# A change to a kernel

A Trainium2 kernel in raw Bass. Each change is traced through the code before it is run; then its result is given, and at the end why.

## The inputs

From the reference program:

~~~python
D_MODEL = 1024
BATCH = 1
SEQ = 512
DEPTH = 1
PLE_DIM = 256
D_RG = D_MODEL // 2
RG_BLOCKS = 8
RG_BLOCK = D_RG // RG_BLOCKS
CONV_WIDTH = 4
RG_C = 8.0
D_HG = D_MODEL // 2
HG_HEAD_DIM = 128
HG_HEADS = D_HG // HG_HEAD_DIM
HG_CHUNK = 64
D_MIX = D_RG + D_HG
D_IN = 2 * D_RG + 4 * D_HG
EPS = 1e-6
DEPTH_2 = 4
CTX_LEN = 256
GRID_W = 64
N_MIXERS = 3
N_CONV_LAYERS = (DEPTH_2 + 2) // N_MIXERS
N_RWKV_LAYERS = (DEPTH_2 + 1) // N_MIXERS
N_ATTN_LAYERS = DEPTH_2 // N_MIXERS
CONV_WIDTH_2 = 31
RWKV_HEAD = 64
RWKV_HEADS = D_MODEL // RWKV_HEAD
DECAY_LORA = 64
ICLR_LORA = 64
ATTN_HEAD = 128
ATTN_Q_HEADS = D_MODEL // 64
ATTN_KV_HEADS = ATTN_Q_HEADS // 2
ATTN_GROUP = ATTN_Q_HEADS // ATTN_KV_HEADS
ATTN_QW = ATTN_Q_HEADS * ATTN_HEAD
ATTN_KVW = ATTN_KV_HEADS * ATTN_HEAD
Q_BLOCK = 128
ROPE_THETA = 10000.0
AXIS_DIM = ATTN_HEAD // 2
NORM_EPS = 1e-6
LN_EPS = 1e-5
GN_EPS = 64e-5
_drawn_inputs = setup_inputs
def setup_inputs(seed=0):
    out = dict(first_inputs(seed))
    for name, value in second_inputs(seed + 1).items():
        if name != "x":
            out[name + "_2"] = value
    return out
def setup_inputs(seed=0):
    import zlib
    import numpy as np
    out = dict(_drawn_inputs(seed))
    spreads = {}
    factors = {'conv_b': 2.735,
     'rg_ba': 8.0,
     'rg_bx': 6.442,
     'hg_lb': 8.0,
     'ple_norm_w': 2.824,
     'b_ple_gate': 2.79,
     'norm_g_2': 2.88,
     'conv_db_2': 4.808,
     'conv_ln_g_2': 5.447,
     'conv_ln_b_2': 6.332,
     'rwkv_w1_2': 8.0,
     'rwkv_w2_2': 8.0,
     'rwkv_a0_2': 3.354,
     'rwkv_a1_2': 2.955,
     'rwkv_a2_2': 2.873,
     'rwkv_ln_g_2': 8.0,
     'rwkv_ln_b_2': 8.0,
     'attn_q_g_2': 8.0,
     'attn_k_g_2': 8.0,
     'final_g_2': 2.864}
    for name, (base, spread) in spreads.items():
        noise = np.random.default_rng([zlib.crc32(name.encode()), seed]).standard_normal(out[name].shape)
        drawn = base * np.exp(spread * noise) if base else spread * noise
        out[name] = jnp.asarray(drawn.astype(out[name].dtype))
    for name, factor in factors.items():
        out[name] = (out[name] * factor).astype(out[name].dtype)
    return out
~~~

## The kernel

This version passes the check below. Parts that the changes do not touch are left out, as marked.

~~~python
from contextlib import ExitStack
import numpy as np
import concourse.bass as bass
from concourse import mybir
P = 128
D = 1024
DT = D // P
TX, TC = 512, 256
TT = TX + TC
CH = 64
NCX, NCC = TX // CH, TC // CH
NSTEP = NCX + NCC
NPAIR = 8
NU = 2 * NSTEP
SLOTS = 4
# ... lines 16 to 20 left out
PAD = TAPS // 2
# ... lines 22 to 78 left out
def weight_plan():
    plan, start = [], {}
    def stage(name, body, mods=None):
# ... lines 82 to 94 left out
    lora = [[(f"lora_{n}1", 0, 0), (f"lora_{n}2", 0, 0)] for n in "wa"]
# ... lines 96 to 105 left out
PLAN, START = weight_plan()
# ... lines 107 to 114 left out
class Ring:
    def __init__(self, ready, parted, direct_done, mod_done):
        self.ready = ready
# ... lines 118 to 123 left out
    def supply(self, sp, ring, weights, upto):
        upto = min(upto, NB)
        while self.issued < upto:
            b = self.issued
            if b < SLOTS:
                sp.dma_start(ring[:, b, :], weights[b, :, :]).then_inc(self.ready[b], 16)
                self.issued += 1
                continue
            n, sl = 0, range(SLOTS)
# ... lines 133 to 136 left out
            if n > 1:
                with sp.Fori(0, n) as i:
                    for s in sl:
                        sem, value = self.freed(b - SLOTS + s)
                        sp.wait_ge(sem, i * (ORDER[b + s] - ORDER[b - SLOTS + s]) + value)
                        sp.dma_start(ring[:, s, :], weights[bass.ds(i * SLOTS + (b + s), 1), :, :]
                                     .rearrange("a p n -> (a p) n")).then_inc(self.ready[s], 16)
                self.issued += n * SLOTS
                continue
            sem, value = self.freed(b - SLOTS)
            sp.wait_ge(sem, value)
            sp.dma_start(ring[:, b % SLOTS, :], weights[b, :, :]).then_inc(self.ready[b % SLOTS], 16)
            self.issued += 1
    def landed(self, eng, b):
        eng.wait_ge(self.ready[b % SLOTS], 16 * (b // SLOTS + 1))
# ... lines 152 to 160 left out
class Chain:
    def __init__(self, sem):
        self.sem, self.n, self.base = sem, 0, 0
    def inc(self, ins):
        self.n += 1
        ins.then_inc(self.sem, 1)
    def wait(self, eng):
        eng.wait_ge(self.sem, self.base + self.n)
# ... lines 169 to 171 left out
def two_blocks(nc, xT, pT, ctxT, vectors, consts, rope, weights, outT):
    ctx = ExitStack()
    names = [0]
    def sem(name):
        names[0] += 1
        return ctx.enter_context(nc.semaphore(f"{name}_{names[0]}"))
# ... lines 178 to 181 left out
    with ctx:
        X = ap(sb("stream", [P, DT, TT]))
        RINGT = ap(sb("ring", [P, SLOTS, DT * P]))
# ... lines 185 to 193 left out
        PS = ap(ctx.enter_context(nc.psum_tensor("ps", [P, 4096], F32)))
        rwkv_dram = nc.dram_tensor("rwkv_spill", [DT, 8, P, TT], F32, kind="Internal").ap()
        y_dram = nc.dram_tensor("y_spill", [DT, P, TT], F32, kind="Internal").ap()
        x_dram = nc.dram_tensor("x_spill", [P, DT * TT], F32, kind="Internal").ap()
        ring_ready = [sem(f"ring_ready{s}") for s in range(SLOTS)]
        blocks_done = sem("blocks_done")
        rounded, parted, direct_done, mod_done = sem("rounded"), sem("parted"), sem("direct_done"), sem("mod_done")
        spread_c, cb_ready = sem("spread_c"), sem("cb_ready")
        loads = sem("loads")
        stores = sem("stores")
        R = Ring(ring_ready, parted, direct_done, mod_done)
        dve_chain = Chain(sem("dve_chain"))
        act_chain = Chain(sem("act_chain"))
        pool_chain = Chain(sem("pool_chain"))
# ... lines 208 to 214 left out
        def memory(name, split, room=ROOM, width=TT):
# ... lines 216 to 292 left out
        def mods_finished(v, layer):
            v.wait_ge(mod_done, ORDER[PLAN.index(("mod_w_2", layer, 23))] + 1)
# ... lines 295 to 304 left out
        def round_block(a, upto):
            while done["round"] < upto:
# ... lines 307 to 310 left out
                act(PARTS["W"][:, j % 2, 0, :], RINGT[:, s, :], ACT.Copy).then_inc(rounded, 1)
# ... lines 312 to 320 left out
        def part_block_vector(v, upto):
            while done["part"] < upto:
# ... lines 323 to 325 left out
                vtt(PARTS["W"][:, j % 2, 1, :], RINGT[:, s, :], PARTS["W"][:, j % 2, 0, :].bitcast(F32), ALU.subtract).then_inc(parted, 1)
                done["part"] += 1
        def tile_product(pe, o, width, area=None, start=True, stop=True, fresh=None, used=None):
# ... lines 329 to 342 left out
        def split_tiles(src, width, limit, area=None):
            base = next_use("split", len(src))
            Hh, Hl = (PARTS["H"][:, e] for e in range(2)) if area is None else area
            with nc.Block() as block:
                @block.scalar
                def _(a):
                    for k, x_ in enumerate(src):
                        act(Hh[:, k, 0:width], x_[:, 0:width], ACT.Copy).then_inc(split_hi, 1)
                    round_block(a, limit)
                @block.vector
                def _(v):
                    for k, x_ in enumerate(src):
                        v.wait_ge(split_hi, base + k + 1)
                        vtt(Hl[:, k, 0:width], x_[:, 0:width], Hh[:, k, 0:width].bitcast(F32), ALU.subtract)
                @block.gpsimd
                def _(g):
                    part_block(g, limit)
# ... lines 360 to 363 left out
        sq_ready, sq_used, in_scaled, in_hi, split_hi, split_low, freed_add = (
            sem(n) for n in ("sq_ready", "sq_used", "in_scaled", "in_hi", "split_hi", "split_low", "freed_add"))
# ... lines 366 to 368 left out
        def norm_stats(src, width, ones_name, scale, eps, rstd, sq, psum):
            n = len(src)
            base = next_use("norm", n)
            with nc.Block() as block:
                @block.scalar
                def _(a):
                    a.preload_act_table_set(LN_EXP)
                    for k in range(n):
                        if k >= 2:
                            a.wait_ge(sq_used, base + k - 1)
                        act(sq[k % 2], src[k], ACT.Square).then_inc(sq_ready, 1)
                    a.wait_ge(sq_used, base + n)
                    alink(act(rstd, psum[:, 0:width], ACT.Ln, scale=scale, bias=EPSC[eps]))
                    alink(act(rstd, rstd, ACT.Exp, scale=-0.5))
                @block.tensor
                def _(pe):
                    for k in range(n):
                        pe.wait_ge(sq_ready, base + k + 1)
                        product(psum, C(ones_name), sq[k % 2], width, k == 0, k == n - 1).then_inc(sq_used, 1)
        RSTD = PS[:, 6 * 512:6 * 512 + TT]
        class Sums:
# ... lines 390 to 393 left out
            def square(self, a, m):
# ... lines 395 to 397 left out
                act(self.acc if m == 0 else self.sq[m % 2], X[:, m, 0:self.width], ACT.Square).then_inc(sq_ready, 1)
            def add(self, v, m):
# ... lines 400 to 402 left out
                vtt(self.acc, self.acc, self.sq[m % 2], ALU.add).then_inc(sq_used, 1)
            def total(self, pe):
                pe.wait_ge(sq_used, self.base + DT - 1)
                product(self.psum, C("ones"), self.acc, self.width, True, True).then_inc(sq_used, 1)
# ... lines 407 to 411 left out
        def layer_input(layer, T_, width, limit, more_gain=None):
# ... lines 413 to 415 left out
            base, base_hi, base_low = (next_use(n, len(tiles)) for n in ("scaled", "hi", "low"))
            def vector(v):
# ... lines 418 to 420 left out
                for n in range(len(tiles) + 2):
                    if n < len(tiles):
                        k, a, b, c = tiles[n]
                        stt(T_[:, k, a:b], X[:, k, a:b], GA[:, k, c:c + 1], RSTD[:, a:b]).then_inc(in_scaled, 1)
                    if n >= 2:
                        k, a, b, c = tiles[n - 2]
                        v.wait_ge(in_hi, base_hi + n - 1)
                        stt(Hl[:, k, a:b], T_[:, k, a:b], MODL[:, layer, k, c:c + 1], Hh[:, k, a:b].bitcast(F32),
                            ALU.add, ALU.subtract).then_inc(split_low, 1)
            def scalar(a_):
                round_block(a_, limit)
                for n, (k, a, b, c) in enumerate(tiles):
                    a_.wait_ge(in_scaled, base + n + 1)
# ... lines 434 to 438 left out
        with nc.Block() as block:
            @block.sync
            def _(sp):
                sp.dma_start(VEC, vectors).then_inc(loads, 16)
                sp.dma_start(X[:, :, 0:TX], xT.rearrange("(k p) t -> p k t", p=P)).then_inc(loads, 16)
                sp.dma_start(CON, consts).then_inc(loads, 16)
                sp.dma_start(X[:, :, TX:TT], ctxT.rearrange("(k p) t -> p k t", p=P)).then_inc(loads, 16)
                R.supply(sp, RINGT, weights, SLOTS)
            @block.scalar
            def _(a):
                a.wait_ge(loads, 64)
                act(SC[:, :, 0], V("c_2", 0, 8), ACT.Silu)
                alink(act(SC[:, :, 1], V("c_ctx_2", 0, 8), ACT.Silu))
            @block.gpsimd
            def _(g):
                for n, e in enumerate((EPS, LN_EPS, GN_EPS, 1e-12)):
                    nc.gpsimd.memset(TINY[:, n:n + 1], e)
                plink(nc.gpsimd.memset(TINY[:, 4:5], 1.0))
        with nc.Block() as block:
            t0, t1, t2, t3 = (TINY[:, 32 + 4 * n:36 + 4 * n] for n in range(4))
            e_ready, e_asked = sem("e_ready"), sem("e_asked")
# ... lines 460 to 489 left out
            def _(a):
                a.wait_ge(e_asked, 1)
                act(TINY[:, 56:60], t1, ACT.Exp, scale=-1.0).then_inc(e_ready, 1)
                act(TINY[:, 60:68], TINY[:, 48:56], ACT.Exp).then_inc(e_ready, 1)
        take = carve()
        RAW = take(20, TX)
        VTOK = take(4, 512)
        XAP = take(4, TX + 4)
        XC, RG, IG, AG = (take(4, TX) for _ in range(4))
# ... lines 499 to 501 left out
        sq, RST = RG.rearrange("p a b -> p (a b)")[:, 0:2 * TX].rearrange("p (a b) -> p a b", a=2), XC[:, 0, :]
# ... lines 503 to 506 left out
            def _(v):
                for k in range(DT):
                    stt(NORM1[:, k, :], X[:, k, 0:TX], V("norm_mix_w", k), RST)
                dlink(nc.vector.memset(XAP[:, :, 0:3], 0.0))
# ... lines 511 to 523 left out
        (bank_free, v_turned, v_read, xc_ready, gates_done, rg_done, tanh_ready, root_asked, root_ready, ln_ready, bc_ready,
         eb_ready, db_ready, ed_ready, q_ready, qk_ready, sc_done, sc_masked, kt_done, kt_read, ds_done, st_ready, o_done,
         osq_ready, osum, rst_ready) = (sem(n) for n in (
# ... lines 527 to 530 left out
        with nc.Block() as block:
            @block.sync
            def _(sp):
                R.supply(sp, RINGT, weights, START["out1"] + SLOTS)
# ... lines 535 to 699 left out
            def _(g):
                part_block(g, 26)
            @block.scalar
            def _(a):
# ... lines 704 to 737 left out
                for n in range(24):
                    round_block(a, n + 3)
                    if n == 1:
                        act(RGW, RINGT[:, R.take_direct(a), :], ACT.Copy).then_inc(direct_done, 1)
# ... lines 742 to 777 left out
                        a.wait_ge(bank_free, 12)
                        act(Q, Q, ACT.Silu).then_inc(q_ready, 1)
                head_output(2)
                head_output(3)
# ... lines 782 to 797 stand in the diff
            base = next_use("add", len(halves) * DT)
            limit = PSTART[stage] + DT + ahead
            S = Sums(width, *sums, lambda m: (freed_add, base + len(halves) * (m + 1)))
# ... lines 801 to 806 stand in the diff
                    if split:
                        round_block(a, PSTART[stage] + 2)
                        split[0](a, base_hi, base_low)
                    a.preload_act_table_set(LN_EXP)
                    for m in range(DT):
                        round_block(a, min(PSTART[stage] + m + 3, limit))
                        if m >= 1:
                            S.square(a, m - 1)
                    round_block(a, limit)
                    S.square(a, DT - 1)
                    S.root(a)
                @block.gpsimd
                def _(g):
                    part_block(g, limit)
                @block.tensor
                def _(pe):
                    if mods:
                        mods[0](pe)
                    for m in range(DT):
                        if m >= 2:
                            pe.wait_ge(freed_add, base + len(halves) * (m - 1))
                        tile_product(pe, PS[:, (m % 2) * 1024:(m % 2) * 1024 + width], width,
                                     fresh=(split_low, base_low, 1) if split and m == 0 else None)
                    S.total(pe)
                @block.vector
                def _(v):
                    if split:
                        split[1](v, base_hi, base_low)
                    if mods:
                        mods[1](v)
# ... lines 837 to 842 stand in the diff
                            if gate is None:
                                vtt(X[:, m, a:b], p, X[:, m, a:b], ALU.add).then_inc(freed_add, 1)
                            else:
                                stt(X[:, m, a:b], p, gate(m, c), X[:, m, a:b], ALU.mult, ALU.add).then_inc(freed_add, 1)
                        if m >= 2:
                            S.add(v, m - 1)
                    S.add(v, DT - 1)
        CB = ST2.rearrange("p a b -> p (a b)").rearrange("p (v n) -> p v n", v=2)
        JUNK = SF.rearrange("p a b -> p (a b)").rearrange("p (v n) -> p v n", v=2)
        CB_PS = PS[:, 2048:4096].rearrange("p (v n) -> p v n", v=2)
# ... lines 853 to 860 left out
        add_products("out1", TX, None, split=plain_split([XC[:, k, :] for k in range(4)] + [O[:, k, :] for k in range(4)], TX),
                     mods=(lambda pe: spread_conditions(pe, CB_PS, (0, 1)), keep_conditions, two_mods),
                     sums=([RAW[:, 0, :], RAW[:, 1, :]], RAW[:, 2, :]))
# ... lines 864 to 868 left out
        sq, csq = take(2, TX), take(2, TC)
        acc, acc_w, cacc = take(TX), take(TX), take(TC)
        W2 = TINY[:, 72:80]
        x_final, w_summed, r1_ready, r2_asked = (sem(n) for n in ("x_final", "w_summed", "r1_ready", "r2_asked"))
        g_read, p_done, p_added = sem("g_read"), sem("p_done"), sem("p_added")
        base_scaled, base_hi, base_low = (next_use(n, DT) for n in ("scaled", "hi", "low"))
        base_csq = next_use("norm", DT)
        S = Sums(TX, [sq[:, 0, :], sq[:, 1, :]], acc, lambda m: (x_final, m + 1))
        S1, S2 = RSTD[:, 0:TX], PS[:, 4 * 512:4 * 512 + TX]
        with nc.Block() as block:
            @block.sync
            def _(sp):
                sp.dma_start(PE_, pT.rearrange("(k p) t -> p k t", p=P)).then_inc(loads, 16)
                R.supply(sp, RINGT, weights, START["conv0"] + SLOTS)
            @block.tensor
            def _(pe):
                for m in range(DT):
# ... lines 886 to 889 left out
                    if m == 0:
                        pe.wait_ge(loads, 80)
# ... lines 892 to 905 left out
            def _(g):
                part_block(g, PSTART["gate1"] + DT)
            @block.scalar
            def _(a):
                round_block(a, PSTART["gate1"] + 2)
                for k in range(DT):
                    a.wait_ge(in_scaled, base_scaled + k + 1)
                    act(PARTS["H"][:, 0, k, :], H[:, k, :], ACT.Copy).then_inc(in_hi, 1)
                for half in range(2):
                    act(WP[:, half, :], RINGT[:, R.take_direct(a), :], ACT.Copy).then_inc(direct_done, 1)
                for m in range(DT):
                    if m >= 2:
                        a.wait_ge(sq_used, base_csq + m - 1)
                    act(cacc if m == 0 else csq[:, m % 2, :], X[:, m, TX:TT], ACT.Square).then_inc(sq_ready, 1)
# ... lines 920 to 935 left out
            def _(v):
                for k in range(DT + 2):
                    if k < DT:
                        stt(H[:, k, :], X[:, k, 0:TX], V("ple_norm_w", k), RSTD[:, 0:TX]).then_inc(in_scaled, 1)
                    if k >= 2:
                        v.wait_ge(in_hi, base_hi + k - 1)
# ... lines 942 to 944 left out
                def weighted(m):
                    if m >= 1:
                        v.wait_ge(w_summed, m)
                        stt(acc_w, sq[:, m % 2, :], W2[:, m:m + 1], acc_w, ALU.mult, ALU.add).then_inc(w_summed, 1)
                        S.add(v, m)
                    else:
                        v.wait_ge(sq_ready, S.base + 1)
                        vts(acc_w, acc, W2[:, 0:1]).then_inc(w_summed, 1)
# ... lines 953 to 958 left out
                for m in range(DT):
# ... lines 960 to 966 left out
                    vtt(X[:, m, 0:TX], X[:, m, 0:TX], GT[:, m, :], ALU.add).then_inc(x_final, 1)
# ... lines 968 to 979 left out
        z_summed, centred, z_scaled, silued, gated_ = (sem(n) for n in ("z_summed", "centred", "z_scaled", "silued", "gated_"))
        conv_sems = tuple(sem(n) for n in ("a_read", "b_read", "gate_read", "pe_taps", "taps_added", "padded"))
        def conv_layer(layer, j_, width):
# ... lines 983 to 986 left out
            YP = take(2, YW)
# ... lines 988 to 990 left out
            sq = sa
            RST = take(TT)
# ... lines 993 to 996 left out
            stage = f"conv{j_}"
# ... lines 998 to 1000 left out
            s_free, diag_ready = sem("s_free"), sem("diag_ready")
# ... lines 1002 to 1025 left out
            def vector_taps(v, m, s):
                for j in range(cut[s], cut[s + 1]):
                    t, n = dve_taps[j]
                    a, b, y = pieces[n]
                    src = YP[:, m % 2, y + t - PAD:y + t - PAD + b - a]
# ... lines 1031 to 1034 left out
                    else:
                        behind = 0 if dve_taps[j - 1][1] == n else 1
                        v.wait_ge(dve_chain.sem, dve_chain.base + dve_chain.n - behind)
# ... lines 1038 to 1043 left out
            with nc.Block() as block:
                @block.sync
                def _(sp):
                    R.supply(sp, RINGT, weights, START[f"convout{j_}"] + SLOTS)
                @block.tensor
                def _(pe):
                    for m in range(DT):
                        for part, read in enumerate((a_read, b_read, g_read)):
                            if m >= 1:
                                pe.wait_ge(read, past + m)
                            tile_product(pe, PS[:, part * 1024:part * 1024 + width], width,
                                         fresh=input_fresh if m == 0 and part == 0 else None)
                            if m >= 1:
                                tensor_taps(pe, m - 1, part)
                    for s in range(3):
                        tensor_taps(pe, DT - 1, s)
                    if j_ == 0:
                        for n in range(MODS_IN1, 24):
                            mod_block(pe, n)
                    pe.wait_ge(a_read, past + DT)
                    for k in range(DT):
                        pe.wait_ge(taps_added, past + k + 1)
                        last = product(PS, C("ones"), Z[:, k, :], width, k == 0, k == DT - 1)
                    last.then_inc(z_summed, 1)
# ... lines 1068 to 1093 left out
                def _(g):
                    part_block(g, PSTART[stage] + 2)
                    nc.gpsimd.memset(YP, 0.0).then_inc(padded, 1)
                @block.vector
                def _(v):
# ... lines 1099 to 1103 left out
                    for m in range(DT):
# ... lines 1105 to 1110 left out
                        part_block_vector(v, PSTART[stage] + min(3 * m + 4, 3 * DT))
# ... lines 1112 to 1121 left out
                    part_block_vector(v, PSTART[stage] + 3 * DT + 2)
            base_centred, base_sq = next_use("scaled", DT), next_use("norm", DT)
            VAR = PS[:, 1024:1024 + width]
            with nc.Block() as block:
                @block.tensor
                def _(pe):
                    for k in range(DT):
                        pe.wait_ge(sq_ready, base_sq + k + 1)
                        product(VAR, C("ones"), sq[:, k % 2, 0:width], width, k == 0, k == DT - 1).then_inc(sq_used, 1)
                @block.scalar
                def _(a):
                    a.wait_ge(z_summed, j_ + 1)
                    act(ME[:, 0:width], PS[:, 0:width], ACT.Copy, scale=1.0 / D).then_inc(centred, 1)
                    a.preload_act_table_set(LN_EXP)
                    for k in range(DT):
                        a.wait_ge(in_scaled, base_centred + k + 1)
                        if k >= 2:
                            a.wait_ge(sq_used, base_sq + k - 1)
                        act(sq[:, k % 2, 0:width], Z[:, k, 0:width], ACT.Square).then_inc(sq_ready, 1)
                    a.wait_ge(sq_used, base_sq + DT)
                    alink(act(RST[:, 0:width], VAR, ACT.Ln, scale=1.0 / D, bias=EPSC[LN_EPS]))
                    alink(act(RST[:, 0:width], RST[:, 0:width], ACT.Exp, scale=-0.5))
                @block.vector
                def _(v):
                    if j_ == 0:
                        mod_bias(1, MODS_IN1)
                    v.wait_ge(centred, j_ + 1)
                    for k in range(DT):
                        vtt(Z[:, k, 0:width], Z[:, k, 0:width], ME[:, 0:width], ALU.subtract).then_inc(in_scaled, 1)
            Hh, Hl = PARTS["H"][:, 0], PARTS["H"][:, 1]
            def silu_and_high(a, base, base_low):
                for k in range(DT + 1):
# ... lines 1154 to 1157 left out
                    if k >= 1:
                        a.wait_ge(gated_, DT * j_ + k)
                        act(Hh[:, k - 1, 0:width], Z[:, k - 1, 0:width], ACT.Copy).then_inc(split_hi, 1)
            def gate_and_low(v, base, base_low):
                for k in range(DT + 2):
# ... lines 1163 to 1167 left out
                    if k >= 2:
                        v.wait_ge(split_hi, base + k - 1)
                        vtt(Hl[:, k - 2, 0:width], Z[:, k - 2, 0:width], Hh[:, k - 2, 0:width].bitcast(F32), ALU.subtract).then_inc(split_low, 1)
            add_products(f"convout{j_}", width, lambda m, c: MODL[:, layer, 16 + m, c:c + 1],
                         2 if j_ == 0 else 0, split=(silu_and_high, gate_and_low),
                         sums=([sa[:, n, 0:width] for n in range(2)], sb_[:, 0, 0:width]))
# ... lines 1174 to 1179 left out
        NSTG = 3
        STG = take(NSTG, TT)
# ... lines 1182 to 1184 left out
        CB_PS = PS[:, 6 * 512:8 * 512].rearrange("p (o n) -> p o n", o=1)
# ... lines 1186 to 1188 left out
        RST = RSTD
        groups = [(0, [("r", 0, m) for m in range(DT)]), (1, [("lora", 0, 0)]), (2, [("k", 1, m) for m in range(DT)]),
                  (4, [("lora", 1, 0)]), (3, [("v", 2, m) for m in range(DT)]), (5, [("g", 3, m) for m in range(DT)])]
        through = [sum(len(g[1]) for g in groups[:e]) for e in range(len(groups) + 1)]
        seq = []
        for _mu, prods in groups:
            seq += prods
            if prods[0][0] == "lora":
                seq += [("wa"[prods[0][1]], d, m) for m in range(DT) for d in range(2)]
        l_ready, hi_ready, h_split, h_used, ev = (sem(n) for n in ("l_ready", "hi_ready", "h_split", "h_used", "ev"))
        second_done = [sem(f"second_done{d}") for d in range(2)]
        base_scaled, base_shifted = next_use("scaled", 2 * DT), next_use("hi", 2 * DT)
# ... lines 1201 to 1210 stand in the diff
                    for a, b, c in HALF:
                        stt(LF[:, k, a:b], XX[:, k, a:b], V("rwkv_mu_2", mu * DT + k),
                            HP[:, k, hoff[c]:hoff[c] + b - a], ALU.mult, ALU.add).then_inc(l_ready, 1)
                def low_part(n, k):
                    v.wait_ge(hi_ready, DT * n + k + 1)
                    vtt(PARTS["H"][:, 1, k, :], LF[:, k, :], PARTS["H"][:, 0, k, :].bitcast(F32), ALU.subtract).then_inc(h_split, 1)
                def scaled_input(k):
                    for a, b, c in HALF:
                        stt(HP[:, k, hoff[c]:hoff[c] + b - a], X[:, k, a:b], GA[:, k, c:c + 1], RST[:, a:b]).then_inc(in_scaled, 1)
                def neighbours(k):
# ... lines 1221 to 1224 left out
                    for a, b, c in HALF:
                        n, o = b - a, hoff[c]
                        v.wait_ge(dve_chain.sem, dve_chain.base + dve_chain.n - 1)
# ... lines 1228 to 1242 left out
                for n in range(1, len(groups)):
# ... lines 1244 to 1250 left out
                        for m in range(12):
                            mod_rows(v, CB, JUNK, (0, 1))
                    for k in range(DT):
                        low_part(n, k)
# ... lines 1255 to 1260 stand in the diff
                def area():
                    return PS[:, (n % 3) * 1024:(n % 3) * 1024 + TT]
                for e, (_mu, prods) in enumerate(groups):
                    for kind, q, m in prods:
# ... lines 1265 to 1272 left out
                    if prods[0][0] == "lora":
                        q = prods[0][1]
                        s = R.take_direct(pe)
                        pe.wait_ge(ev, n)
                        for m in range(DT):
                            for d in range(2):
                                pe.wait_ge(ev, n - 2)
                                product(area(), RINGT[d * 64:d * 64 + 64, s, m * P:m * P + P], (TW, TA)[q][d * 64:d * 64 + 64, :],
# ... lines 1281 to 1288 left out
            def _(g):
                part_block(g, limit)
            @block.scalar
            def _(a):
# ... lines 1293 to 1300 left out
                def shift(k):
                    for j, (p, q, c) in enumerate(HALF):
                        a.wait_ge(in_scaled, base_scaled + 2 * k + j + 1)
# ... lines 1304 to 1312 left out
                for n, (kind, q, m) in enumerate(seq):
# ... lines 1314 to 1321 left out
                    else:
                        a.wait_ge(second_done[q], DT * "wa".index(kind) + m + 1)
                    src = PS[:, (n % 3) * 1024:(n % 3) * 1024 + TT]
                    if kind == "lora":
                        act((TW, TA)[q], src, (ACT.Tanh, ACT.Copy)[q]).then_inc(ev, 1)
                        continue
                    sl = stored % NSTG
                    if stored >= NSTG:
                        a.wait_ge(slot_stored[sl], 16 * (stored // NSTG))
                    stored += 1
                    if kind in "wa":
                        ins = act(STG[:, sl, :], src, ACT.Sigmoid, bias=V({"w": "rwkv_w0_2", "a": "rwkv_a0_2"}[kind], q * DT + m))
                        at = (4 if kind == "w" else 6) + q
                    else:
                        ins = act(STG[:, sl, :], src, ACT.Silu if kind == "g" else ACT.Copy)
                        at = q
# ... lines 1338 to 1353 stand in the diff
        HALFC = NSTEP // 2
        NLV = 5
        NCHAIN = NSTEP - 2
        XX = take(8, HALFC, 2, 2, CH)
# ... lines 1358 to 1375 left out
        IN = X.rearrange("p k t -> p (k t)").rearrange("p (q t) -> p q t", q=8)
        DECAY = float(np.exp(-0.5))
        HS = (slice(0, 64), slice(64, 128))
        NUNIT = 2 * NPAIR
# ... lines 1380 to 1410 left out
        def fill_unit(name, p):
# ... lines 1412 to 1421 left out
            return i // 2 if 0 <= i // 2 < NPAIR else None
# ... lines 1423 to 1426 left out
        for p in range(FIRST, LAST):
            for name, e in FILLS:
                w = fill_unit(name, p)
                if w is not None:
                    n = len(bank_of)
                    bank_of[name, w, e] = (n % NFB, n // NFB + 1)
        fill_done = [sem(f"fill_done{b}") for b in range(NFB)]
        fill_read = [sem(f"fill_read{b}") for b in range(NFB)]
# ... lines 1435 to 1441 left out
            return fill_read[bank_of[key][0]], bank_of[key][1]
        def fill_bank(*key):
            return FB + bank_of[key][0]
        def room_for(pe, *key):
# ... lines 1446 to 1452 stand in the diff
             "t_done", "t_copied", "ob_done", "q_done", "pq_ready", "n_masked", "chain_done", "state_ready", "scanned",
             "e_ready", "d_ready", "kf_ready", "kt_ready", "bk_ready", "b0_ready", "a_ready", "r_ready", "kk_squared", "kk_root",
             "kk_ready", "bon_added", "bon_scaled", "bon_ready", "rt_ready", "scaled_row", "y_ready", "y_out", "setup_done",
             "ebc_ready", "gained"))
        def level(w, lv, e):
            return 2 * (NLV * w + lv) + e + 1
        def at(job, name, p, *args):
            w = fill_unit(name, p)
            return job(w, *args) if w is not None else None
        def scan_tensor(pe):
            def turned(name, src):
                def job(w, e):
                    room_for(pe, name, w, e)
                    o = PS[:, fill_bank(name, w, e) * 512:fill_bank(name, w, e) * 512 + 3 * P].rearrange("p (j t) -> p j t", j=3)
                    for j in pairs_of(e):
                        last = nc.tensor.transpose(o[:, j - 3 * e, :], src(w, j), C("ident"))
                    last.then_inc(*done_inc(name, w, e))
                return job
            def values(i, e):
                pe.wait_ge(in_loaded[2], 16 * (i + 1))
# ... lines 1473 to 1492 left out
            def channel_sums(name, weight, src):
                def job(i, e):
                    room_for(pe, name, i, e)
                    o = PS[:, fill_bank(name, i, e) * 512:fill_bank(name, i, e) * 512 + HALFC * CH]
                    for h in range(2):
                        last = mm(o[HS[h]], weight(h), src(i)[HS[h], cols(e)])
# ... lines 1499 to 1725 left out
        def scan_vector(v):
# ... lines 1727 to 1736 left out
            def decayed_r(w):
                v.wait_ge(in_loaded[0], 16 * (w // 2 + 1))
# ... lines 1739 to 1743 left out
            def cumulate(w):
                d, i = w % 2, w // 2
                o = 1 if d == 0 else -1
                v.wait_ge(in_loaded[4 + d], 16 * (i + 1))
# ... lines 1748 to 1829 left out
            def finish_out(i):
# ... lines 1831 to 1835 left out
                v.wait_ge(in_loaded[3], 16 * (i + 1))
# ... lines 1837 to 1910 left out
        def scan_scalar(a):
# ... lines 1912 to 1946 left out
            def k_factor(w):
                d, i = w % 2, w // 2
                a.wait_ge(in_loaded[6 + d], 16 * (i + 1))
# ... lines 1950 to 1954 left out
            def kk_square(i):
                a.wait_ge(in_loaded[1], 16 * (i + 1))
# ... lines 1957 to 2052 left out
        def scan_pool(gp):
# ... lines 2054 to 2065 left out
            def scaled_k(w):
                gp.wait_ge(kf_ready, w + 1)
                gp.wait_ge(in_loaded[1], 16 * (w // 2 + 1))
# ... lines 2069 to 2076 left out
            def grown_b(w):
                gp.wait_ge(kk_ready, w // 2 + 1)
                gp.wait_ge(in_loaded[6 + w % 2], 16 * (w // 2 + 1))
# ... lines 2080 to 2083 left out
            def bonus_add(i):
# ... lines 2085 to 2087 left out
                gp.wait_ge(in_loaded[6], 16 * (i + 1))
                gp.wait_ge(in_loaded[7], 16 * (i + 1))
                nc.gpsimd.tensor_tensor(BON, IN[:, 6, :], IN[:, 7, :], ALU.add).then_inc(bon_added, 1)
            def bonus_weights(i):
# ... lines 2092 to 2094 left out
                gp.wait_ge(in_loaded[0], 16 * (i + 1))
# ... lines 2096 to 2117 left out
        def scan_sync(sp):
            def load(q, i):
                sp.dma_start(IN[:, q, :], rwkv_dram[i, q]).then_inc(in_loaded[q], 16)
            def k_row(i):
                if i > 0:
                    sp.wait_ge(kt_ready, 2 * i)
                    sp.wait_ge(kk_ready, i)
                    sp.wait_ge(bon_ready, i)
                load(1, i)
            def a_rows(i):
                if i > 0:
                    sp.wait_ge(b0_ready, 2 * i)
                    sp.wait_ge(bon_added, i)
                load(6, i)
                load(7, i)
            def r_row(i):
                if i > 0:
                    sp.wait_ge(r_ready, 2 * i)
                    sp.wait_ge(bon_ready, i)
                load(0, i)
            def v_row(i):
                if i > 0:
                    for e in range(2):
                        sp.wait_ge(*read_at("BO", i - 1, e))
                load(2, i)
            def w_rows(i):
                if i > 0:
                    sp.wait_ge(scanned, 2 * i - 1)
                load(4, i)
                if i > 0:
                    sp.wait_ge(scanned, 2 * i)
                load(5, i)
            def gate_row(i):
                if i > 0:
                    sp.wait_ge(y_ready, i)
                load(3, i)
# ... lines 2154 to 2164 stand in the diff
                    k_row(i + 1)
                    a_rows(i + 1)
                    r_row(i + 1)
                    v_row(i + 1)
                if i + 2 < NPAIR:
                    w_rows(i + 2)
# ... lines 2171 to 2174 left out
            store(NPAIR - 2)
            gate_row(NPAIR - 1)
            store(NPAIR - 1)
            sp.wait_ge(y_out, 16 * NPAIR)
        with nc.Block() as block:
            @block.sync
            def _(sp):
                scan_sync(sp)
            @block.tensor
            def _(pe):
                scan_tensor(pe)
            @block.vector
            def _(v):
                scan_vector(v)
            @block.scalar
            def _(a):
                scan_scalar(a)
            @block.gpsimd
            def _(gp):
                scan_pool(gp)
        memory("rwkv_out", True)
# ... lines 2196 to 2209 stand in the diff
        GF = kept("gate", NQ * TX)
        G = GF.rearrange("p (h t) -> p h t", h=NQ)
        memory("attn", True, ROOM - NQ * TX)
        take = carve()
        Q = take(NQ, TX)
        VT_ = take(KTILES, D)
        K = X
# ... lines 2217 to 2219 left out
        CB_PS = PS[:, 6 * 512:8 * 512].rearrange("p (o n) -> p o n", o=1)
        freed, v_turned, v_read = sem("freed"), sem("v_turned"), sem("v_read")
# ... lines 2222 to 2229 left out
        sqd, summed, rst_, normed, roped, rotated = (sem(n) for n in ("sqd", "summed", "rst", "normed", "roped", "rotated"))
# ... lines 2231 to 2233 left out
        with nc.Block() as block:
            @block.sync
            def _(sp):
                sp.dma_start(x_dram, X.rearrange("p k t -> p (k t)")).then_inc(stores, 16)
                sp.dma_start(ROPE.rearrange("p a t -> p (a t)"), rope).then_inc(loads, 16)
                R.supply(sp, RINGT, weights, START["attnout"] + SLOTS)
# ... lines 2240 to 2269 left out
            def _(v):
# ... lines 2271 to 2274 left out
                def turn(r):
                    x_ = tiles[r][0]
                    v.wait_ge(roped, r + 1)
                    dve_chain.inc(vtt(rot_bank(r), rot_bank(r), ROPE[:, 1, :]))
                    dve_chain.inc(vtt(x_[:, 0:TX], x_[:, 0:TX], ROPE[:, 0, :]))
# ... lines 2280 to 2286 stand in the diff
                for n, (kind, m) in enumerate(kinds):
                    if n < 24:
                        mod_rows(v, CB, JUNK, (0,))
                    if 0 <= n - 3 < NT_:
# ... lines 2291 to 2293 left out
                    if n == 24:
                        mods_finished(v, 3)
# ... lines 2296 to 2302 left out
            def _(g):
                part_block(g, limit)
            @block.scalar
            def _(a):
# ... lines 2307 to 2316 left out
                for n, (kind, m) in enumerate(kinds):
                    round_block(a, min(PSTART["attn_qk"] + n + 3, limit))
                    a.wait_ge(blocks_done, PSTART["attn_qk"] + n + 1)
                    if n == 2:
                        a.wait_ge(stores, 32)
# ... lines 2322 to 2346 left out
        s_done, negmax, exped, scaled, tr0, tr1, cp0, cp1, pv_done, o_read = (
            sem(n) for n in ("s_done", "negmax", "exped", "scaled", "tr0", "tr1", "cp0", "cp1", "pv_done", "o_read"))
        with nc.Block() as block:
# ... lines 2350 to 2386 left out
            def _(v):
                def maxima(n):
                    v.wait_ge(s_done, n + 1)
                    dlink(nc.vector.reduce_max(STAT[:, n % 2, 0:1], PS[:, (n % 2) * 1024:(n % 2) * 1024 + TT], AX.X))
# ... lines 2391 to 2414 left out
            def _(a):
                def exponentials(n):
                    a.wait_ge(negmax, n + 1)
                    if n >= 2:
                        a.wait_ge(tr1, n - 1)
                    act(PR[:, n % 2, :], PS[:, (n % 2) * 1024:(n % 2) * 1024 + TT], ACT.Exp, bias=STAT[:, n % 2, 1:2],
                        scale=SCALE, accum_out=STAT[:, n % 2, 2:3]).then_inc(exped, 1)
                def turned(n):
                    h, qb = n // NQB, n % NQB
                    a.wait_ge(tr0, n + 1)
                    if n >= 8 and qb == 0:
                        a.wait_ge(pv_done, h - 1)
                    act(PTS[:, h % 2, 0:4, qb * P:qb * P + P], PS[:, 2048:2560].rearrange("p (k t) -> p k t", k=4), ACT.Copy).then_inc(cp0, 1)
                exponentials(0)
                for n in range(N):
                    if n + 1 < N:
                        exponentials(n + 1)
                    turned(n)
# ... lines 2433 to 2435 left out
        area("parts", "sums", 3 * TX)
        take = carve()
        sq, acc = take(2, TX), take(TX)
        base_hi, base_low = next_use("split", NQ), next_use("low", NQ)
        added = sem("added")
        S = Sums(TX, [sq[:, 0, :], sq[:, 1, :]], acc, lambda m: (added, m + 1))
        with nc.Block() as block:
            @block.sync
            def _(sp):
                sp.dma_start(X.rearrange("p k t -> p (k t)"), x_dram).then_inc(loads, 16)
                R.supply(sp, RINGT, weights, START["conv1"] + SLOTS)
            @block.scalar
            def _(a):
                round_block(a, PSTART["attnout"] + 2)
                for h in range(NQ):
                    act(PARTS["H"][:, 0, h, :], G[:, h, :], ACT.Copy).then_inc(split_hi, 1)
                a.preload_act_table_set(LN_EXP)
                for m in range(DT):
                    for half in range(2):
                        round_block(a, min(PSTART["attnout"] + 2 * m + half + 3, PSTART["conv1"]))
                    if m >= 1:
                        S.square(a, m - 1)
                S.square(a, DT - 1)
                S.root(a)
            @block.gpsimd
            def _(g):
                part_block(g, PSTART["conv1"])
            @block.tensor
            def _(pe):
                for m in range(DT):
                    if m >= 2:
                        pe.wait_ge(added, m - 1)
                    for half in range(2):
                        tile_product(pe, PS[:, (m % 2) * 512:(m % 2) * 512 + 512], TX, start=half == 0, stop=half == 1,
                                     area=tuple(PARTS["H"][:, e, DT * half:DT * half + DT] for e in range(2)),
                                     fresh=(split_low, base_low + DT * half, 1) if m == 0 else None)
                S.total(pe)
            @block.vector
            def _(v):
# ... lines 2475 to 2481 stand in the diff
                        ALU.mult, ALU.add).then_inc(added, 1)
                    if m >= 2:
                        S.add(v, m - 1)
                S.add(v, DT - 1)
# ... lines 2486 to 2490 left out
        out_stored = sem("out_stored")
        base_out = next_use("scaled", DT)
        with nc.Block() as block:
            @block.vector
            def _(v):
                for k in range(DT):
                    stt(OUT[:, k, :], X[:, k, 0:TX], V("final_g_2", k), RSTD[:, 0:TX]).then_inc(in_scaled, 1)
            @block.sync
            def _(sp):
                for k in range(DT):
                    sp.wait_ge(in_scaled, base_out + k + 1)
                    sp.dma_start(outT[k * P:k * P + P, :], OUT[:, k, :]).then_inc(out_stored, 16)
                sp.wait_ge(out_stored, 16 * DT)
def pack(inputs):
# ... lines 2505 to 2529 left out
    weights = np.stack([block(*b) for b in PLAN])
    vectors = np.concatenate([a[n].reshape(-1, P).T for n in VT], 1)
    out = {"xT": a["x"][0].T, "pT": a["p"][0, 0].T, "ctxT": a["ctx_2"][0].T, "vectors": vectors,
           "consts": constants(), "rope": rope_tables(), "weights": weights}
# ... lines 2534 to 2544 left out
~~~

## The check

Each version is built for the chip and then run in the instruction-level simulator with its race detector on. The run must end, and the outputs must be finite and agree with the reference within bounds. A version can fail by a data race, a semaphore race, a deadlock, NaN or inf, wrong values, a read of memory that it has not written, or a refusal by the build. The simulator fills memory that was never written with NaN and refuses most reads of bytes that still belong to an earlier tile. The race detector takes semaphore waits and drains, with what follows from them, as order. Queue order serves between TensorE's matmuls and transposes, except in the row-tile case below; on another engine it does not order a compute instruction's write after an earlier compute instruction's read, whatever the distance. It also counts as data races, when nothing orders them, two engines on one PSUM bank and 32-partition quadrant, reads included; two matmuls from different row tiles of one tiling mode into one bank and quadrant; and two Pool instructions in which different Q7 cores both read or both write the same 16 partitions, the cores being counted from each operand's start partition. A wait on an engine's compute instruction covers its earlier compute instructions. Most reads of SBUF or PSUM bytes last written under another tensor's name are refused, padding included.

## Change 1, to the kernel above

~~~diff
--- before.py
+++ after.py
@@ -782,16 +782,18 @@
                 a.preload_act_table_set(LN_EXP)
                 for h in range(4):
                     inverse_root(h)
-        def plain_split(src, width):
+        def plain_split(src, width, ready=None):
             def high(a, base, base_low):
                 for k, x_ in enumerate(src):
+                    if ready is not None:
+                        a.wait_ge(*ready(k))
                     act(PARTS["H"][:, 0, k, 0:width], x_[:, 0:width], ACT.Copy).then_inc(split_hi, 1)
             def low(v, base, base_low):
                 for k, x_ in enumerate(src):
                     v.wait_ge(split_hi, base + k + 1)
                     vtt(PARTS["H"][:, 1, k, 0:width], x_[:, 0:width], PARTS["H"][:, 0, k, 0:width].bitcast(F32), ALU.subtract).then_inc(split_low, 1)
             return high, low
-        def add_products(stage, width, gate, ahead=2, split=None, mods=None, sums=None):
+        def add_products(stage, width, gate, ahead=2, split=None, mods=None, sums=None, bring=None, stream=None):
             base_hi = next_use("split", DT) if split else 0
             base_low = next_use("low", DT) if split else 0
             halves = [(0, TX, 0), (TX, TT, 1)][:1 if width == TX else 2]
@@ -801,6 +803,8 @@
             with nc.Block() as block:
                 @block.sync
                 def _(sp):
+                    if bring is not None:
+                        bring(sp, base_hi)
                     R.supply(sp, RINGT, weights, min(b for b in [*START.values(), NB] if b > START[stage]) + SLOTS)
                 @block.scalar
                 def _(a):
@@ -837,6 +841,8 @@
                     for m in range(DT):
                         if mods:
                             mods[2](v, m)
+                        if stream is not None:
+                            v.wait_ge(*stream(m))
                         v.wait_ge(blocks_done, PSTART[stage] + m + 1)
                         for a, b, c in halves:
                             p = PS[:, (m % 2) * 1024 + a:(m % 2) * 1024 + b]
@@ -1201,10 +1207,22 @@
         slot_stored = [sem(f"slot_stored{s}") for s in range(NSTG)]
         NO = len(seq)
         limit = PSTART["rwkvout"]
+        in_loaded = [sem(f"in_loaded{q}") for q in range(8)]
+        first_v = [s for s in seq if s[0] != "lora"].index(("v", 2, 0)) + 1
         with nc.Block() as block:
             @block.sync
             def _(sp):
+                sp.dma_start(x_dram, X.rearrange("p k t -> p (k t)")).then_inc(stores, 16)
+                R.supply(sp, RINGT, weights, START["rwkvout"] - 6)
+                sp.wait_ge(stores, 16)
+                sp.wait_ge(in_scaled, base_scaled + 2 * DT)
+                for sl in range(NSTG):
+                    sp.wait_ge(slot_stored[sl], 16 * len(range(sl, first_v, NSTG)))
+                for q in (4, 5, 1, 6, 7, 0, 2):
+                    sp.dma_start(X[:, q, :], rwkv_dram[0, q]).then_inc(in_loaded[q], 16)
                 R.supply(sp, RINGT, weights, START["rwkvout"] + SLOTS)
+                for sl in range(NSTG):
+                    sp.wait_ge(slot_stored[sl], 16 * len(range(sl, NO - 2, NSTG)))
             @block.vector
             def _(v):
                 def lerp(mu, k):
@@ -1255,6 +1273,7 @@
                     v.wait_ge(h_split, DT * (n + 1))
                 for m in range(12):
                     mod_rows(v, CB, JUNK, (0, 1))
+                mods_finished(v, 2)
             @block.tensor
             def _(pe):
                 n = 0
@@ -1338,16 +1357,6 @@
                     ins.then_inc(ev, 1)
                     a.wait_ge(ev, n + 1)
                     a.dma_start(rwkv_dram[m, at], STG[:, sl, :]).then_inc(slot_stored[sl], 16)
-        with nc.Block() as block:
-            @block.sync
-            def _(sp):
-                for sl in range(NSTG):
-                    sp.wait_ge(slot_stored[sl], 16 * len(range(sl, NO - 2, NSTG)))
-                sp.dma_start(x_dram, X.rearrange("p k t -> p (k t)")).then_inc(stores, 16)
-                sp.wait_ge(stores, 16)
-            @block.vector
-            def _(v):
-                mods_finished(v, 2)
         kept("none", 0)
         memory("scan", False)
         take = carve()
@@ -1446,7 +1455,6 @@
             b, n = bank_of[key]
             if n > 1:
                 pe.wait_ge(fill_read[b], n - 1)
-        in_loaded = [sem(f"in_loaded{q}") for q in range(8)]
         (t_done, t_copied, ob_done, q_done, pq_ready, n_masked, chain_done, state_ready, scanned, e_ready, d_ready,
          kf_ready, kt_ready, bk_ready, b0_ready, a_ready, r_ready, kk_squared, kk_root, kk_ready, bon_added, bon_scaled, bon_ready,
          rt_ready, scaled_row, y_ready, y_out, setup_done, ebc_ready, gained) = (sem(n) for n in (
@@ -2154,11 +2162,6 @@
             def store(i):
                 sp.wait_ge(y_ready, i + 1)
                 sp.dma_start(y_dram[i], YT).then_inc(y_out, 16)
-            w_rows(0)
-            k_row(0)
-            a_rows(0)
-            r_row(0)
-            v_row(0)
             w_rows(1)
             for i in range(NPAIR):
                 if i + 1 < NPAIR:
@@ -2196,14 +2199,15 @@
         take = carve()
         YR = take(DT, TT)
         sq, acc = take(2, TT), take(TT)
-        with nc.Block() as block:
-            @block.sync
-            def _(sp):
-                sp.dma_start(YR, y_dram.rearrange("k p t -> p k t")).then_inc(loads, 16)
-                sp.dma_start(X.rearrange("p k t -> p (k t)"), x_dram).then_inc(loads, 16)
-                sp.wait_ge(loads, 112)
+        def bring_back(sp, base_hi):
+            for k in range(DT):
+                sp.dma_start(YR[:, k, :], y_dram[k]).then_inc(in_loaded[k], 16)
+            for k in range(DT):
+                sp.wait_ge(split_hi, base_hi + k + 1)
+                sp.dma_start(X[:, k, :], x_dram[:, k * TT:(k + 1) * TT]).then_inc(in_loaded[k], 16)
         add_products("rwkvout", TT, lambda m, c: MODL[:, 1, 16 + m, c:c + 1], 0,
-                     split=plain_split([YR[:, k, :] for k in range(DT)], TT), sums=([sq[:, 0, :], sq[:, 1, :]], acc))
+                     split=plain_split([YR[:, k, :] for k in range(DT)], TT, lambda k: (in_loaded[k], 16 * (NPAIR + 1))),
+                     bring=bring_back, stream=lambda m: (in_loaded[m], 16 * (NPAIR + 2)), sums=([sq[:, 0, :], sq[:, 1, :]], acc))
         NQ, NKV = 16, 8
         KTILES = TT // P
         SCALE = float(P) ** -0.5
@@ -2280,7 +2284,7 @@
                     dve_chain.wait(v)
                     vtt(x_[:, 0:TX], rot_bank(r), x_[:, 0:TX], ALU.add).then_inc(rotated, 1)
                 input_vector(v)
-                v.wait_ge(loads, 128)
+                v.wait_ge(loads, 96)
                 v.wait_ge(spread_c, 5)
                 nc.vector.tensor_copy(CB, CB_PS).then_inc(cb_ready, 1)
                 v.wait_ge(cb_ready, 5)
@@ -2475,7 +2479,7 @@
                 for h in range(NQ):
                     v.wait_ge(split_hi, base_hi + h + 1)
                     vtt(PARTS["H"][:, 1, h, :], G[:, h, :], PARTS["H"][:, 0, h, :].bitcast(F32), ALU.subtract).then_inc(split_low, 1)
-                v.wait_ge(loads, 144)
+                v.wait_ge(loads, 112)
                 for m in range(DT):
                     v.wait_ge(blocks_done, PSTART["attnout"] + 2 * m + 2)
                     stt(X[:, m, 0:TX], PS[:, (m % 2) * 512:(m % 2) * 512 + 512], MODL[:, 2, 16 + m, 0:1], X[:, m, 0:TX],
~~~

### Trace

**1. The hunks in order.**
- `plain_split` gains an optional `ready(k)` wait on ScalarE before each `act` that fills `PARTS["H"][:,0,k]`. `add_products` gains `bring` and `stream`.
- The sync body of `add_products` runs `bring(sp, base_hi)` before `R.supply`.
- VectorE waits `stream(m)` before adding into X tile m.
- The RWKV projection block: `in_loaded` is created earlier and `first_v` is new. Sync stores X to `x_dram`, supplies part of the ring, waits, loads seven X rows from `rwkv_dram[0]`, supplies the rest and waits for `slot_stored`.
- `mods_finished(v, 2)` moves into that block's VectorE body, and the block that followed is removed.
- The old `in_loaded` line and the five `*_row(0)` calls in the scan are removed.
- `bring_back` replaces the YR/X load block.
- Two `loads` thresholds drop by 32.

**2. Order of the projection loads: do all seven rows exist in DRAM?**
`seq` without lora entries is r 8, w 16, k 8, a 16, v 8, g 8, or 64 items. The index of `("v", 2, 0)` is 48, so `first_v = 49`. The m=0 rows are r0 to row 0 (item 0), w to rows 4 and 5 (items 8, 9), k0 to row 1 (item 24), a to rows 6 and 7 (items 32, 33) and v0 to row 2 (item 48). All are below 49. Row 3 (g0, item 56) is not among `(4, 5, 1, 6, 7, 0, 2)`.

The waits are slot 0: items 0,3,..,48, 17 stores, 272; slot 1: 1..46, 16 stores, 256; slot 2: 2..47, 16 stores, 256. Each covers its slot's share of items 0..48.

**3. Can a later store fill those counts early?**
The Trainium skill's DMA page warns that two DMAs in flight on one semaphore can meet a wait without the first having landed. ScalarE runs `a.wait_ge(slot_stored[sl], 16 * (stored // NSTG))` before reusing a slot. At `stored` = 50, slot 2, it waits 256, so store 17 of that slot is issued only after 16 have landed. One store per slot semaphore is in flight, so each threshold has one meaning. Later stores go to m≥1 or to row 3, disjoint from the rows being read.

**4. Overwriting X while it is still needed.**
The readers of X in the printed lines are the `x_dram` store and `scaled_input`, which does `.then_inc(in_scaled, 1)` for each of two halves of eight k. Sync waits `stores` 16, the full count of the first store on that semaphore, then `base_scaled + 2 * DT`, that is +16, which is the last `scaled_input`. `base_scaled` reserved exactly 2*DT. The first store only reads X, as VectorE does, so their overlap is harmless. `lerp` reads XX and HP. Parts of `neighbours` and `shift` are left out; `shift` waits on `in_scaled`, which points to HP, and whether a left-out line reads X cannot be shown. The printed ordering closes.

**5. Does holding back the ring deadlock?**
Sync first supplies up to `START["rwkvout"] - 6`. After v0 there are 7 v and 8 g blocks, so v0 lies at START-16 or earlier, mods included. ScalarE's rounding lookahead is a few blocks and stays within START-7 while it reaches v0. Everything v0's store needs is already issued before sync waits. Freeing earlier blocks depends on rounding, Pool parting, direct use and mod rows, and none of these waits on `in_loaded` in this block. When v0 has landed, the rest is supplied. Splitting one `supply` call in two changes only the grouping; the grouping lines are left out, but single steps use `b % SLOTS` and the same `freed` values. No cycle.

**6. What the removed block provided.**
Its `slot_stored` waits are now the last lines of sync: 64 items give 22, 21 and 21 stores, with `NO - 2 = 64`. Its `x_dram` store is now first, and its `stores` wait comes after the first part of the supply. Its `mods_finished` follows the last `mod_rows` on VectorE. That target was reached by all work of the same block before, so with the ring fully supplied it is reached now. The final supply precedes the last sync waits and does not hang on VectorE's new wait, because that wait comes after all VectorE work.

**7. The scan with row 0 preloaded.**
`IN` is a view of X with q=8, so `X[:, q, :]` and `IN[:, q, :]` are the same bytes under one name. Consumers wait `16 * (i + 1)`, so i=0 needs 16, which the early load gives. `w_rows(1)` waits `scanned` 1 before `load(4, 1)` and `scanned` 2 before `load(5, 1)`, both after pair 0's use. `k_row(1)` waits for `kt_ready` 2, `kk_ready` 1 and `bon_ready` 1 as before. A middle trip, i=3, calls `k_row(4)` and `w_rows(5)` unchanged. Row 3 was not among the removed calls, so `gate_row(0)` is in the left-out loop lines. At the end every row has had eight loads, so every `in_loaded[q]` is 128.

**8. `bring_back`.**
Eight DMAs put `y_dram[k]` in `YR[:, k, :]` and raise `in_loaded[k]` to 144. ScalarE waits `16 * (NPAIR + 1)` = 144 before reading tile k. The X reload of tile k raises the same semaphore to 160, but sync issues it after `split_hi >= base_hi + k + 1`, and that increment follows ScalarE's wait for 144. The two DMAs on one semaphore never overlap. k=0, 4 and 7 behave alike.

VectorE's low part reads YR after `split_hi`, which carries the DMA's completion. It then waits `in_loaded[m]` 160, `16 * (NPAIR + 2)`, before `X[:, m, a:b]` is read and written. `S.square` comes behind that add through `freed_add`.

The DRAM side: the scan's `sp.wait_ge(y_out, 16 * NPAIR)` lands all y rows. `x_dram[:, k * TT:(k + 1) * TT]` matches the `p (k t)` layout of the store, 768 columns a tile.

**9. Does sync, blocked in `bring`, starve the weights?**
ScalarE runs `round_block(a, PSTART[stage] + 2)` before the split, needing two blocks. The previous supply reached `START["rwkvout"] + SLOTS`, four blocks. The eight high parts then need only YR. All `split_hi` arrive and supply resumes. TensorE's first product waits on `split_low`, not on sync. This closes.

**10. The `loads` thresholds.**
Four loads give 64 and `PE_` gives 80. The removed block had added 32. Rope now reaches 96, matching `wait_ge(loads, 96)`, and the X reload 112, matching the other edit. `stores` is 16 in the projection block and 32 in attention, where `a.wait_ge(stores, 32)` stands. Attention's new write of `x_dram` follows VectorE's waits for all eight reload reads in the preceding block.

**11. Names, operands and space.**
`in_loaded` is defined before all users, with eight semaphores as before. No buffer is added, and no engine operand changes its memory. All new DMAs are plain, equal-dtype copies issued on sync between SBUF and DRAM with partitions in dim 0.

**12. Weighing.**
The riskiest access is the write of X rows in the projection block. The waits on `stores` 16 and `in_scaled` +16 close it against the printed readers, and the slot counts 272/256/256 close its DRAM source. The shared `in_loaded` semaphores are kept apart by `split_hi`. What remains is a possible left-out reader of X. The forecast is a pass.

Verdict before the run: it passes the check (chance of passing: 88 in 100).

### Result

The version passed the check. It also gave the right result on a Trainium2 chip.

## Why change 1 passed

A near version failed with a semaphore race:

~~~text
SemaphoreRace: SP (I-26747) increments semaphore 181:in_loaded0_82 from 144 to 160 and is not ordered after Activation (I-26780)'s wait for it >= 144, which can be met by SP (I-26739) (incremented it to 144) and also by this update: on hardware the wait may pass after either.
~~~

From that version to this one:

~~~diff
--- before.py
+++ after.py
@@ -805,5 +805,5 @@
                 def _(sp):
                     if bring is not None:
-                        bring(sp)
+                        bring(sp, base_hi)
                     R.supply(sp, RINGT, weights, min(b for b in [*START.values(), NB] if b > START[stage]) + SLOTS)
                 @block.scalar
@@ -2200,8 +2200,9 @@
         YR = take(DT, TT)
         sq, acc = take(2, TT), take(TT)
-        def bring_back(sp):
+        def bring_back(sp, base_hi):
             for k in range(DT):
                 sp.dma_start(YR[:, k, :], y_dram[k]).then_inc(in_loaded[k], 16)
             for k in range(DT):
+                sp.wait_ge(split_hi, base_hi + k + 1)
                 sp.dma_start(X[:, k, :], x_dram[:, k * TT:(k + 1) * TT]).then_inc(in_loaded[k], 16)
         add_products("rwkvout", TT, lambda m, c: MODL[:, 1, 16 + m, c:c + 1], 0,
~~~

The easiest place to break is `bring_back`. `in_loaded[k]` counts both the YR load (128 to 144) and the X reload (144 to 160), and ScalarE waits for 144 before it reads `YR[:, k, :]`.

The near version issued both DMAs with nothing between them. The message names exactly this for `in_loaded0_82`: SP I-26739 brings it to 144, SP I-26747 takes it to 160, and Activation I-26780's wait for 144 "can be met" by either. The Trainium skill's DMA page gives the hardware reason: each DMA adds its 16 in parts, so the reload's early parts can fill the count while part of YR is still missing.

This version passes `base_hi` in and adds `sp.wait_ge(split_hi, base_hi + k + 1)` before each reload. `split_hi` reaches that value only when ScalarE's copy of tile k is complete. That copy follows its wait for 144, so the increment to 160 is ordered after the wait. VectorE's later wait for 160 has one meaning.

The added wait makes no cycle. The high parts need only YR and the two blocks rounded first, and the earlier supply went to `START["rwkvout"] + SLOTS`.

The early row loads hold by the `stores`, `in_scaled` and `slot_stored` waits, with thresholds 272, 256 and 256.

The trace in hindsight. The forecast was right. Step 8 decided it: it found two DMAs on one `in_loaded[k]` and closed the doubt with the `split_hi` wait that the near version lacks. Recounting gives 64 stores, `first_v` 49, slot counts 17, 16 and 16, and final slot counts 22, 21 and 21, all as written.

Step 4 rested partly on left-out lines: whether `neighbours` or `shift` reads X late is not printed. Step 5 took the rounding lookahead as "a few blocks", partly from left-out lines. The simulator pass settles both doubts for the checker, and the separate chip run gave the right result.

To carry over. When a block-wide load is split so that two DMAs raise the same semaphore and a wait falls between their thresholds, check that the second DMA's issue is ordered after that wait, for example through an increment the waiting engine makes after it, or after the increments that the wait counted.
